# A change to a kernel

A Trainium2 kernel in Tile. Each change is traced through the code before it is run; then its result is given, and at the end why.

## The inputs

From the reference program:

~~~python
D_MODEL = 1024
BATCH = 1
SEQ = 128
DEPTH = 2
DEC_BATCH = 1
DEC_SEQ = 256
PAST_LEN = 128
GRID_W = 64
NA_HEADS = 8
NA_DH = 64
NA_ROWS = 8
NA_COLS = 16
NA_QCOL_BLOCK = 16
NA_KCOL_BLOCK = 32
DIFF_HEADS = 4
DIFF_DH = 64
RET_HEADS = 8
RET_DH = 64
RET_CHUNK = 128
LRU_WIDTH = 512
LRU_BLOCKS = 8
LRU_CONV = 4
LRU_C = 8.0
N_BRANCH = 4
BRANCH_W = 512
D_FF = 4 * D_MODEL
ROPE_BASE = 10000.0
QUERY_BLOCK = 128
EPS = 1e-6
NEG_INF = -1e30
NA_W = NA_HEADS * NA_DH
DIFF_QK_W = 2 * DIFF_HEADS * DIFF_DH
DIFF_V_W = DIFF_HEADS * 2 * DIFF_DH
RET_W = RET_HEADS * RET_DH
IN_WIDTHS = (NA_W, NA_W, NA_W, DIFF_QK_W, DIFF_QK_W, DIFF_V_W, RET_W, RET_W, RET_W, RET_W, LRU_WIDTH, LRU_WIDTH, N_BRANCH * D_MODEL)
IN_WIDTH = sum(IN_WIDTHS)
kernel_name = "hybrid_flow_backbone_ctx_prefix_step"
~~~

The reference program's inputs, by name, type and shape:

~~~text
x_prompt: float32 [1, 128, 1024]
x_sample: float32 [1, 256, 1024]
cache_na_k: float32 [1, 2, 8, 128, 64]
cache_na_v: float32 [1, 2, 8, 128, 64]
cache_diff_k: float32 [1, 2, 2, 4, 128, 64]
cache_diff_v: float32 [1, 2, 4, 128, 128]
state_ret_fwd: float32 [1, 2, 8, 64, 64]
state_ret_bwd: float32 [1, 2, 8, 64, 64]
state_lru_fwd: float32 [1, 2, 512]
state_lru_bwd: float32 [1, 2, 512]
c: float32 [1, 1024]
c_ctx: float32 [1024]
ada_w: float32 [2, 1024, 6144]
ada_b: float32 [2, 6144]
norm_mix_pre: float32 [2, 1024]
norm_mix_post: float32 [2, 1024]
norm_ffn_pre: float32 [2, 1024]
norm_ffn_post: float32 [2, 1024]
w_in: float32 [2, 1024, 10240]
na_rpb: float32 [2, 8, 15, 31]
diff_lq1: float32 [2, 64]
diff_lk1: float32 [2, 64]
diff_lq2: float32 [2, 64]
diff_lk2: float32 [2, 64]
diff_norm: float32 [2, 128]
ret_theta_fwd: float32 [2, 8]
ret_theta_bwd: float32 [2, 8]
ret_norm: float32 [2, 512]
lru_conv_w: float32 [2, 4, 512]
lru_conv_b: float32 [2, 512]
lru_wa_fwd: float32 [2, 8, 64, 64]
lru_ba_fwd: float32 [2, 512]
lru_wx_fwd: float32 [2, 8, 64, 64]
lru_bx_fwd: float32 [2, 512]
lru_lam_fwd: float32 [2, 512]
lru_wa_bwd: float32 [2, 8, 64, 64]
lru_ba_bwd: float32 [2, 512]
lru_wx_bwd: float32 [2, 8, 64, 64]
lru_bx_bwd: float32 [2, 512]
lru_lam_bwd: float32 [2, 512]
w_branch: float32 [2, 4, 512, 1024]
w_out: float32 [2, 1024, 1024]
mlp_w1: float32 [2, 1024, 4096]
mlp_w2: float32 [2, 4096, 1024]
~~~

## The kernel

This version passes the check below. Parts that the changes do not touch are left out, as marked.

~~~python
import math
from contextlib import ExitStack
import numpy as np
import concourse.bass as bass
import concourse.tile as tile
from concourse import mybir
from concourse._compat import with_exitstack
F32 = mybir.dt.float32
F32R = mybir.dt.float32r
AF = mybir.ActivationFunctionType
ALU = mybir.AluOpType
PSUM = bass.MemoryType.PSUM
DRAM = bass.MemoryType.DRAM
# ... lines 14 to 19 left out
C_ID, C_ROT, C_MASK, C_COS, C_SIN, C_REL, C_IO, C_ZF, C_ZB, C_END = (
    0, 128, 256, 320, 576, 832, 1216, 1472, 1473, 1474)
R_MIX, R_FFN, R_CB, R_CW, R_BAF, R_BXF, R_LF, R_BAB, R_BXB, R_LB, R_SF, R_SB, R_RN, R_DN, R_END = (
    0, 8, 16, 20, 36, 40, 44, 48, 52, 56, 60, 64, 68, 72, 73)
def shape_constants():
    t = np.zeros((128, C_END), np.float32)
# ... lines 26 to 33 left out
    kc = np.arange(64)[None, :]
    start = np.clip(qc - 8, 0, 48)
    t[:, C_MASK:C_MASK + 64] = np.where((kc >= start) & (kc < start + 16), 0.0, -1e30)
# ... lines 37 to 50 left out
def hybrid_flow_kernel(ctx: ExitStack, tc: tile.TileContext, I, O):
    nc = tc.nc
    cp = ctx.enter_context(tc.tile_pool(name="cp", bufs=1))
    wp = ctx.enter_context(tc.tile_pool(name="wp", bufs=1))
    sp = ctx.enter_context(tc.tile_pool(name="sp", bufs=1))
# ... lines 56 to 61 left out
    mm = nc.tensor.matmul
    BUFS = {"raw": 2, "wh": 3, "wl": 3}
    def wtile(shape, dt, tag):
        return wp.tile(shape, dt, tag=tag, name=tag, bufs=BUFS[tag])
    def stile(shape, tag, bufs, dt=F32):
        return sp.tile(shape, dt, tag=tag, name=tag, bufs=bufs)
    def ctile(tag):
        return stile([128, 392], tag, 4)
    def tmp():
        return stile([128, 392], "tmp", 9)
    def half():
        return stile([128, 512], "half", 4)
    def big():
        return stile([128, 1024], "big", 4)
    def small(n, tag="small", bufs=24):
        return stile([128, n], tag, bufs)
    def bank(tag="y"):
        return ps.tile([128, 512], F32, tag=tag, name=tag, bufs=6 if tag == "y" else 2)
# ... lines 80 to 86 stand in the diff
    def transpose(out, in_, n=128):
        nc.tensor.transpose(out, in_, ident[0:n, 0:n])
    condT = cp.tile([128, KT, 32], F32, name="condT")
    dve.memset(condT, 0.0)
    pt = bank()
    transpose(pt[:, 0:16], rp[0:16], 16)
    th = small(16)
# ... lines 94 to 97 left out
    mhalf = cp.tile([128, 8], F32, name="mhalf")
# ... lines 99 to 105 left out
    def x_src(l, t):
        if l == 0:
            return I["x_prompt"][0] if t == 0 else I["x_sample"][0, (t - 1) * 128:t * 128]
        return xscr[t * 128:(t + 1) * 128]
    xscr = dp.tile([NTOK, D], F32, name="xscr")
    def load_x(l):
        xs = []
        for t in range(3):
            x = big()
# ... lines 115 to 126 stand in the diff
                                ("lru_lam_bwd", R_LB, 4), ("state_lru_fwd", R_SF, 4), ("state_lru_bwd", R_SB, 4),
                                ("ret_norm", R_RN, 4), ("diff_norm", R_DN, 1)):
                s = I[n]
                s = s[0, l] if n.startswith("state") else s[l]
                if n == "lru_conv_w":
                    s = s.rearrange("i (r c) -> (i r) c", c=128)
# ... lines 133 to 145 stand in the diff
        for d, n in enumerate(("ret_theta_fwd", "ret_theta_bwd")):
            s = I[n]
            nc.scalar.dma_start(thv[:, :, d], bass.AP(tensor=s.tensor, offset=s.offset, ap=[[0, 128], [8, 2], [1, 8]]))
        dl = half().rearrange("p (i l c) -> p i l c", i=4, l=2)
        for i, n in enumerate(("diff_lq1", "diff_lk1", "diff_lq2", "diff_lk2")):
            s = I[n]
            nc.scalar.dma_start(dl[:, i], bass.AP(tensor=s.tensor, offset=s.offset, ap=[[0, 128], [64, 2], [1, 64]]))
# ... lines 153 to 159 left out
        for l in range(DEPTH):
            for d, row in enumerate((R_LF, R_LB)):
                lam = pps[l][:, row:row + 4]
# ... lines 163 to 189 left out
        lp = cp.tile([128, 48], F32, name="lp")
# ... lines 191 to 195 left out
        junk = tmp()[:, 0:64]
        for l in range(DEPTH):
            for c in range(2):
                dve.tensor_mul(junk, dl[:, 2 * c, l], dl[:, 2 * c + 1, l])
                dve.tensor_reduce(e2[:, 2 * l + c:2 * l + c + 1], junk, mybir.AxisListType.X, ALU.add)
        pool.tensor_tensor(e2, ec[:, 0:4], e2, op=ALU.pow)
        yield
        for l in range(DEPTH):
            pp = pps[l]
            li = 0.8 - 0.6 * math.exp(-0.3 * l)
            nlam = cp.tile([128, 1], F32, name=f"nlam{l}")
            dve.tensor_sub(nlam, e2[:, 2 * l + 1:2 * l + 2], e2[:, 2 * l:2 * l + 1])
            dve.tensor_scalar(nlam, nlam, -li, None, op0=ALU.add)
            hb = cp.tile([128, 24], F32, name=f"hb{l}")
            dve.tensor_scalar(hb, pp[:, R_BAF:R_BAF + 24], 0.5, None, op0=ALU.mult)
            dn = cp.tile([128, 1], F32, name=f"dn{l}")
            dve.tensor_scalar(dn, pp[:, R_DN:R_DN + 1], 1.0 - li, None, op0=ALU.mult)
            rn = cp.tile([128, 4], F32, name=f"rn{l}")
            dve.tensor_scalar(rn, pp[:, R_RN:R_RN + 4], 0.5, None, op0=ALU.mult)
            lg = lp[:, 16 * l:16 * l + 16].rearrange("p (d h) -> p d h", d=2)
            lgc = cp.tile([128, 2, 4], F32, name=f"lgc{l}")
            dve.tensor_copy(lgc[0:64], lg[0:64, :, 0::2])
            dve.tensor_copy(lgc[64:128], lg[64:128, :, 1::2])
            nlb = cp.tile([128, 8], F32, name=f"nlb{l}")
            dve.tensor_scalar(nlb, lg[:, 1], -1.0, None, op0=ALU.mult)
            zt = cp.tile([128, 8, 2], F32, name=f"zt{l}")
            for d, col in enumerate((C_ZF, C_ZB)):
                dve.tensor_scalar(zt[:, :, d], lg[:, d], cst[:, col:col + 1], None, op0=ALU.mult)
            act(zt, zt, AF.Exp)
# ... lines 225 to 234 stand in the diff
    LA = 2
    side, active, stream = [], [], []
    def add_load(src, view, pieces):
        ld = dict(src=src, view=view, pieces=[], raw=None, left=len(pieces))
        for sl, dims, fn, pre in pieces:
            ld["pieces"].append(dict(load=ld, sl=sl, dims=dims, fn=fn, pre=pre, op=None, whole=False))
        loads.append(ld)
    def issue_loads(n):
        while state["load"] < min(n, len(loads)):
            i = state["load"]
            if i >= BUFS["raw"] and loads[i - BUFS["raw"]]["left"]:
                break
            ld = loads[i]
            raw = wtile([128, 2048], F32, "raw")
            ld["raw"] = ld["view"](raw)
            nc.sync.dma_start(ld["raw"], ld["src"])
            state["load"] += 1
    def prepare(i):
        while state["split"] <= min(i, len(stream) - 1):
            p = stream[state["split"]]
            ld = p["load"]
            if ld["raw"] is None:
                issue_loads(state["load"] + 1)
# ... lines 258 to 261 left out
            else:
# ... lines 263 to 265 left out
                act(hi, s, AF.Copy)
# ... lines 267 to 270 left out
        issue_loads(len(loads))
    def later(gen, tag, gap=0, wait=2):
        side.append((state["slot"] + wait, gap, gen, tag))
    def step_side():
        while side and state["slot"] >= side[0][0] and state["slot"] - state["last"] >= side[0][1]:
            active.append(side.pop(0)[2:])
# ... lines 277 to 284 left out
    def run_stream():
        stream.extend(p for ld in loads for p in ld["pieces"])
        i = 0
        while i < len(stream):
            p = stream[i]
            prepare(i + LA)
            if p["pre"]:
                p["pre"]()
# ... lines 293 to 301 left out
        return (sp.tile([128, KT, NTOK], F32R, tag="hh", name="hh"), sp.tile([128, KT, NTOK], F32R, tag="hl", name="hl"))
    def halves(v):
        return v[:, 0:512], v[:, 512:1024]
    def sum_squares(parts, in_psum):
        ss = small(2)
        act(half(), parts[0], AF.Square, accum_out=ss[:, 0:1])
        if in_psum:
            act(half(), parts[1], AF.Square, accum_out=ss[:, 1:2])
        else:
            dve.scalar_tensor_tensor(half(), parts[1], 1.0, parts[1], op0=ALU.mult, op1=ALU.mult, accum_out=ss[:, 1:2])
# ... lines 312 to 318 left out
    def post_norm(x, t, y, G):
# ... lines 320 to 325 left out
        d = half()
# ... lines 327 to 329 left out
        d = half()
# ... lines 331 to 333 left out
    def pre_norm(x, t, H, AB, tag):
# ... lines 335 to 339 left out
        hh, hl = H
        xn = [half() for _ in range(2)]
        dve.tensor_scalar(xn[0], x[:, 0:512], r, None, op0=ALU.mult)
        act(xn[1], x[:, 512:1024], AF.Copy, scale=r)
        yield
        ps_ = [bank(tag) for _ in range(2)]
# ... lines 346 to 350 left out
        dst = slice(t * 128, (t + 1) * 128)
        for n in range(2):
            p = ps_[n]
            hf = half()
            for j in range(4):
                k = n * 4 + j
                s = slice(j * 128, (j + 1) * 128)
# ... lines 358 to 362 left out
            act(hh[:, n * 4:n * 4 + 4, dst], hv, AF.Copy)
            dve.tensor_sub(hl[:, n * 4:n * 4 + 4, dst], hv, hh[:, n * 4:n * 4 + 4, dst])
            yield
    def weave(gens, offsets, at, ended):
        alive = set(range(len(gens)))
        s = 0
        while alive:
            if s in at:
                at[s]()
            for g in sorted(alive):
                if s >= offsets[g] and next(gens[g], "end") == "end":
                    alive.remove(g)
                    if ended:
                        ended[g]()
            s += 1
    def until(g, n):
        for _ in range(n):
            next(g)
            yield
# ... lines 382 to 384 left out
    def add_ada(l, g, done, now):
        st = {}
        def start():
            br, pr = half(), half()
            dve.memset(br, 0.0)
            dve.memset(pr, 1.0)
            for q in range(2):
                nc.scalar.dma_start(br[q::32], I["ada_b"][l, g * 2048:(g + 1) * 2048].rearrange("(g c) -> g c", g=4))
                if g:
                    gain = I["norm_mix_post" if g == 1 else "norm_ffn_post"][l].rearrange("(g c) -> g c", g=2)
# ... lines 395 to 397 left out
        def piece(k):
            def fn(raw):
                if k == 0:
                    st["acc"] = bank()
                if k == (0 if now else KT - 3):
                    start()
                for c in range(4):
                    mm(st["acc"][32 * c:32 * c + 32], condT[:, k], raw[:, c * 512:(c + 1) * 512],
                       start=k == 0, stop=k == KT - 1, tile_position=(0, 32 * c))
                if k == KT - 1:
                    R = stile([128, 512], "R", 2) if g else half()
                    dve.tensor_add(R, st["acc"], st["br"])
                    dve.tensor_mul(R, R, st["pr"])
                    def finish():
                        p = bank()
                        for j in range(4):
                            transpose(p[:, j * 128:(j + 1) * 128], R[:, j * 128:(j + 1) * 128])
                        mod = stile([128, 4, 4, 2], "mod", 4)
# ... lines 416 to 420 left out
                    if now:
                        for _ in finish():
                            pass
                    else:
                        later(finish(), "ada")
            return fn
        for k in range(KT):
            src = I["ada_w"][l, k * 128:(k + 1) * 128, g * 2048:(g + 1) * 2048]
            add_load(src, lambda raw: raw, [(None, None, piece(k), None)])
    def scale_cols(mod, c0, pp, row):
        A = stile([128, KT, 2], "A", 2)
        sc = mod[:, c0:c0 + 2].rearrange("p g j q -> p (g j) q")
        for q in range(2):
            dve.scalar_tensor_tensor(A[:, :, q], sc[:, :, q], 1.0, pp[:, row:row + 8], op0=ALU.add, op1=ALU.mult)
        return A
    def gain_tiles(R, r0):
        G = []
        for q in range(2):
            g = []
            for n in range(2):
                t = stile([128, 512], "v", 6)
                s = R[r0 + 32 * n + q:r0 + 32 * n + q + 1, :]
                nc.sync.dma_start(t, bass.AP(tensor=s.tensor, offset=s.offset, ap=[list(s.ap[0]), [0, 128], [1, 512]]))
                g.append(t)
            G.append(g)
        return G
    def triple(p, pairs):
        n = len(pairs)
        for i, (ah, al, bh, bl) in enumerate(pairs):
            mm(p, ah, bh, start=i == 0, stop=False)
            mm(p, ah, bl, start=False, stop=False)
            mm(p, al, bh, start=False, stop=i == n - 1)
    def add_proj_cm(l, c0, n, H, evac, pre=None):
        def piece(i):
            def fn(hi, lo):
                p = bank("mm")[:, 0:NTOK]
# ... lines 457 to 460 left out
        for i in range(0, n, 2):
            src = I["w_in"][l][:, c0 + i * 128:c0 + i * 128 + 256].rearrange("(k p) c -> p k c", p=128)
            add_load(src, lambda raw: raw.rearrange("p (k c) -> p k c", k=KT),
                     [((lambda v, s=s: v[:, :, s * 128:(s + 1) * 128]),
                       (lambda t: t.rearrange("p (k c) -> p k c", k=KT)),
                       piece(i + s), pre if i + s == 0 else None) for s in range(2)])
    def add_proj_tm(l, c0, H, evac, pre=None):
        st = {}
        def part(kq, t, hi, lo):
            hh, hl = H()
            if kq == 0:
                st[t] = bank()
            tk = slice(t * 128, (t + 1) * 128)
            p = st[t]
            for kk in range(2):
                k = kq * 2 + kk
                mm(p, hh[:, k, tk], hi[:, kk], start=k == 0, stop=False)
                mm(p, hl[:, k, tk], hi[:, kk], start=False, stop=False)
                mm(p, hh[:, k, tk], lo[:, kk], start=False, stop=k == KT - 1)
# ... lines 480 to 486 left out
        for khalf in range(2):
            src = I["w_in"][l][khalf * 512:(khalf + 1) * 512, c0:c0 + 512].rearrange("(k p) c -> p k c", p=128)
            add_load(src, lambda raw: raw.rearrange("p (k c) -> p k c", k=4),
                     [((lambda v, s=s: v[:, 2 * s:2 * s + 2]), (lambda t: t.rearrange("p (k c) -> p k c", k=2)),
                       piece(khalf * 2 + s), pre if khalf + s == 0 else None) for s in range(2)])
        return part
    def add_layer(l):
        S = {}
        P = lambda k: LP[l][k]
        def vtile():
            return stile([128, 512], "v", 6)
        def heads(v, n):
            return v.rearrange("p (h d) -> p h d", h=n)
        def v_evac(name, out=None, n=8):
            S[name] = [None] * 3
            def ev(t, p):
                v = vtile()
                act(v, p, AF.Copy)
                S[name][t] = v
                if t == 0 and out is not None:
                    nc.scalar.dma_start(out.rearrange("h t d -> t h d"), heads(v, n))
            return ev
# ... lines 509 to 530 stand in the diff
            for j in range(4):
                transpose(p[:, j * 128:(j + 1) * 128], tiles[j][:, 0:128])
            ko = half()
            act(ko, p, AF.Copy)
            n = 8 // len(outs)
            for i, o in enumerate(outs):
                nc.scalar.dma_start(o, heads(ko[:, i * (512 // len(outs)):(i + 1) * (512 // len(outs))], n))
            yield
        def softmax_stats(sc, W):
            nm = small(1)
            dve.tensor_reduce(nm, sc, mybir.AxisListType.X, ALU.max, negate=True)
            e = tmp()[:, 0:W]
# ... lines 543 to 548 left out
        def rope(x):
            p = bank()[:, 0:256]
            mm(p, rot, x[:, 128:384], start=True, stop=True)
            a = tmp()[:, 0:256]
            pool.tensor_tensor(a, x[:, 128:384], cst[:, C_COS:C_COS + 256], op=ALU.mult)
            b = tmp()[:, 0:256]
            dve.tensor_mul(b, p, cst[:, C_SIN:C_SIN + 256])
            dve.tensor_add(x[:, 128:384], a, b)
        def rope_task(x):
            rope(x)
            yield
        def dq_evac(i, p):
# ... lines 561 to 566 stand in the diff
            act(t[:, 0:NTOK], p, AF.Copy)
            S["dk"][i] = t
# ... lines 569 to 575 stand in the diff
        def diff_head(h):
            pr, rb = h // 2, 64 * (h % 2)
            js = (pr, 2 + pr)
            rs = slice(rb, rb + 64)
            q = [S["dq"][j] for j in js]
            k = [S["dk"][j] for j in js]
            at = big()
            atv = at[:, 0:768].rearrange("p (b t c) -> p b t c", b=3, t=2)
# ... lines 584 to 590 left out
            def sample(t):
                er = []
                for c in range(2):
                    s = bank()[:, 0:384]
                    lq = q[c][rs, 128 + 128 * t:256 + 128 * t]
                    mm(s[:, 0:256], lq, k[c][rs, 128:384], start=True, stop=True)
                    mm(s[:, 256:384], lq, S["dctx"][0][rs, js[c]], start=True, stop=True)
                    er.append(softmax_stats(s, 384))
                return combine(er, 384)
            def put(a, t):
                p = bank()
                for b in range(3):
                    transpose(p[:, b * 128:(b + 1) * 128], a[:, b * 128:(b + 1) * 128])
                act(atv[:, :, t], p[:, 0:384].rearrange("p (b c) -> p b c", b=3), AF.Copy)
# ... lines 605 to 608 left out
            s = bank()
            er = []
            for c in range(2):
                mm(s[:, c * 128:(c + 1) * 128], q[c][rs, 0:128], k[c][rs, 0:128], start=True, stop=True)
            for c in range(2):
                er.append(softmax_stats(s[:, c * 128:(c + 1) * 128], 128))
            ap = combine(er, 128)
# ... lines 616 to 621 stand in the diff
            yield
            o = bank()[:, 0:384]
            hs = slice(h * 128, (h + 1) * 128)
            vs = [S["dv"][1], S["dv"][2], S["dctx"][1]]
            mm(o[:, 0:128], at[:, 768:896], S["dv"][0][:, hs], start=True, stop=True)
            for t in range(2):
                for b in range(3):
                    mm(o[:, 128 + t * 128:256 + t * 128], atv[:, b, t], vs[b][:, hs], start=b == 0, stop=b == 2)
            ss = small(3)
            for r in range(3):
                act(tmp()[:, 0:128], o[:, r * 128:(r + 1) * 128], AF.Square, accum_out=ss[:, r:r + 1])
            rr = rstd_(ss, 3, 128)
# ... lines 634 to 639 stand in the diff
                transpose(p[:, r * 128:(r + 1) * 128], on[:, r * 128:(r + 1) * 128])
            y = q[h % 2][:, 0:384]
            act(y, p, AF.Copy, scale=P("dn"))
            S["yB"][h] = y
            yield
        S["yB"] = [None] * 4
        S["yfree"] = True
        S["xd"], S["gg"], S["yD"] = [None] * 4, [None] * 4, [None] * 4
        NL = 386
        def lx_evac(j, p):
            xp = tmp()
# ... lines 651 to 653 left out
            act(xp[:, 1:129], p[:, 0:128], AF.Copy)
            act(xp[:, 131:387], p[:, 128:384], AF.Copy)
            xd = ctile("setB_x")
            cw = lambda i: P("pp")[:, R_CW + 4 * i + j:R_CW + 4 * i + j + 1]
            dve.tensor_scalar(xd[:, 0:NL], xp[:, 0:NL], cw(0), P("pp")[:, R_CB + j:R_CB + j + 1], op0=ALU.mult, op1=ALU.add)
            for i in range(1, 4):
                dve.scalar_tensor_tensor(xd[:, 0:NL], xp[:, i:NL + i], cw(i), xd[:, 0:NL], op0=ALU.mult, op1=ALU.add)
            S["xd"][j] = xd
        def lg_evac(j, p):
            g = ctile("setB_g")
            gv = g[:, 0:NTOK]
            act(gv, p, AF.Copy)
            a = tmp()[:, 0:NTOK]
            act(a, p, AF.Square)
            dve.tensor_scalar(a, a, 0.044715, 1.0, op0=ALU.mult, op1=ALU.add)
            pool.tensor_tensor(a, a, gv, op=ALU.mult)
            act(a, a, AF.Tanh, scale=GELU_C)
            dve.scalar_tensor_tensor(gv, a, 1.0, gv, op0=ALU.add, op1=ALU.mult)
            S["gg"][j] = g
# ... lines 673 to 688 stand in the diff
            for d in range(2):
                base = 12 * d
# ... lines 691 to 697 stand in the diff
                kl = P("kl")[:, d, j:j + 1]
                L, u = ths
                dve.tensor_scalar(L, L, kl, kl, op0=ALU.mult, op1=ALU.add)
                dve.scalar_tensor_tensor(u, u, 1.0, xd, op0=ALU.add, op1=ALU.mult)
                a = tmp()[:, 0:NL]
                act(a, L, AF.Exp)
                act(L, L, AF.Tanh)
                sq = tmp()[:, 0:NL]
                pool.tensor_tensor(sq, a, a, op=ALU.mult)
                dve.scalar_tensor_tensor(L, sq, 1.0, L, op0=ALU.add, op1=ALU.mult)
                A.append(a)
                U.append(u)
                Sq.append(L)
# ... lines 711 to 714 left out
            for d in range(2):
# ... lines 716 to 718 left out
                st = P("pp")[:, (R_SF, R_SB)[d] + j:(R_SF, R_SB)[d] + j + 1]
                for s, init in ((slice(0, 128), 0.0), (slice(130, 386), st)):
# ... lines 721 to 724 left out
                hs.append(h)
            pool.tensor_copy(hst[:, j:j + 1], hs[0][:, 127:128])
            pool.tensor_copy(hst[:, 4 + j:5 + j], hs[1][:, 0:1])
            gg = S["gg"][j]
            for s, o in ((slice(0, 128), slice(0, 128)), (slice(130, 386), slice(128, 384))):
                pool.tensor_tensor(hs[0][:, s], hs[0][:, s], hs[1][:, s], op=ALU.add)
                dve.scalar_tensor_tensor(gg[:, o], hs[0][:, s], 0.5, gg[:, o], op0=ALU.mult, op1=ALU.mult)
# ... lines 732 to 737 stand in the diff
                act(ho, p[0:8, 0:128], AF.Copy)
                nc.scalar.dma_start(O["lru_f"][0, l].rearrange("(r c) -> r c", c=128), ho[0:4])
                nc.scalar.dma_start(O["lru_b"][0, l].rearrange("(r c) -> r c", c=128), ho[4:8])
                yield
        S["rq"], S["rk"], S["sg"], S["yC"] = [None] * 4, [None] * 4, [None] * 4, [None] * 4
        def rg_evac(j, p):
            g = ctile("setA_g")
            gv = g[:, 0:NTOK]
            a = tmp()[:, 0:NTOK]
# ... lines 747 to 753 stand in the diff
        def rk_evac(j, p):
# ... lines 755 to 765 stand in the diff
        def ret_pair(j):
            q, k = S["rq"][j], S["rk"][j]
            v = S["rv"]
            Dm = []
            for hh in range(2):
                h = 2 * j + hh
                a = tmp()[:, 0:384]
                rel = cst[:, C_REL:C_REL + 384]
# ... lines 774 to 776 left out
                Dm.append(a)
            qx = []
            io = cst[:, C_IO:C_IO + 256]
            for d in range(2):
                e = tmp()[:, 0:256]
                act(e, io if d == 0 else io[:, ::-1], AF.Exp, scale=P("lgc")[:, d, j:j + 1])
                pool.tensor_tensor(e, e, q[:, 128:384], op=ALU.mult)
                qx.append(e)
            yield
            inn = []
            for hh in range(2):
                r = slice(64 * hh, 64 * hh + 64)
                b = big()
                p = bank()
                for m in range(2):
                    mm(p[:, m * 256:(m + 1) * 256], k[r, 128 + 128 * m:256 + 128 * m], q[r, 128:384], start=True, stop=True)
                dve.tensor_mul(b[:, 0:256], p[:, 0:256], Dm[hh][:, 128:384])
                dve.tensor_mul(b[:, 256:512], p[:, 256:512], Dm[hh][:, 0:256])
                inn.append(b)
            yield
            for hh in range(2):
                r = slice(64 * hh, 64 * hh + 64)
                p = bank()[:, 0:128]
                mm(p, k[r, 0:128], q[r, 0:128], start=True, stop=True)
                dve.tensor_mul(inn[hh][:, 512:640], p, Dm[hh][:, 128:256])
            p = bank()[:, 0:128]
            transpose(p, k[:, 0:128])
            kz = tmp()[:, 0:256].rearrange("p (h d c) -> p h d c", h=2, d=2)
# ... lines 805 to 810 stand in the diff
                hs = slice((2 * j + hh) * 64, (2 * j + hh) * 64 + 64)
                mm(o[:, hh * 64:hh * 64 + 64], inn[hh][:, 512:640], v[0][:, hs], start=True, stop=True)
            for t in range(2):
                oc = slice(128 + t * 128, 256 + t * 128)
                for d in range(2):
                    mm(o[:, oc], qx[d][:, t * 128:(t + 1) * 128], sbd[:, d, j], start=d == 0, stop=False)
                for hh in range(2):
                    hs = slice((2 * j + hh) * 64, (2 * j + hh) * 64 + 64)
                    for m in range(2):
                        mm(o[:, 128 + t * 128 + hh * 64:192 + t * 128 + hh * 64],
                           inn[hh][:, m * 256 + t * 128:m * 256 + t * 128 + 128], v[1 + m][:, hs],
                           start=False, stop=m == 1 and hh == 1)
            for hh in range(2):
                hs = slice((2 * j + hh) * 64, (2 * j + hh) * 64 + 64)
                mm(o[:, 384 + hh * 64:448 + hh * 64], kz[:, hh].rearrange("p d c -> p (d c)"), v[0][:, hs], start=True, stop=True)
            so = tmp()[:, 0:128]
            act(so, o[:, 384:512], AF.Copy)
            sq = tmp()[:, 0:384]
            act(sq, o[:, 0:384], AF.Square)
            ss = small(6)
            dve.tensor_reduce(ss, sq.rearrange("p (r c) -> p r c", r=6), mybir.AxisListType.X, ALU.add)
            rr = rstd_(ss, 6, 64)
            on = tmp()[:, 0:384]
            dve.tensor_tensor(on.rearrange("p (r c) -> p r c", r=6), o[:, 0:384].rearrange("p (r c) -> p r c", r=6),
                              rr[:, :, None].to_broadcast([128, 6, 64]), op=ALU.mult)
# ... lines 836 to 841 stand in the diff
            y = q[:, 0:384]
            dve.scalar_tensor_tensor(y, p, P("rn")[:, j:j + 1], S["sg"][j], op0=ALU.mult, op1=ALU.mult)
            S["yC"][j] = y
            yield
        S["nq"], S["nk"], S["yA"] = [None] * 4, [None] * 4, [None] * 4
        def backward(t):
            return t[:, 128:384].rearrange("p (r c) -> p r c", r=4)[:, :, ::-1]
        def nq_evac(i, p):
            t = ctile("setB_x")
# ... lines 851 to 862 stand in the diff
                later(S["split_yA"](), "yA")
# ... lines 864 to 878 stand in the diff
            def sample(t):
                es = []
                for hh in range(2):
                    r = slice(64 * hh, 64 * hh + 64)
                    s = bank()[:, 0:384]
                    lq = q[r, 128 + 128 * t:256 + 128 * t]
                    loc, cx = (slice(0, 256), slice(256, 384)) if t == 0 else (slice(128, 384), slice(0, 128))
                    mm(s[:, loc], lq, k[r, 128:384], start=True, stop=True)
# ... lines 887 to 893 stand in the diff
                    rr = small(1)
                    dve.reciprocal(rr, sm)
                    dve.tensor_scalar(z, z, rr, None, op0=ALU.mult)
                    es.append(z)
                return es
            def put(es, t):
                order = (0, 1, 2) if t == 0 else (2, 0, 1)
                for hh in range(2):
                    p = bank()
                    for c in range(3):
                        transpose(p[:, order[c] * 128:(order[c] + 1) * 128], es[hh][:, c * 128:(c + 1) * 128])
                    act(ptv[hh][:, :, t], p[:, 0:384].rearrange("p (b c) -> p b c", b=3), AF.Copy)
# ... lines 906 to 911 stand in the diff
            ep = []
            for hh in range(2):
                r = slice(64 * hh, 64 * hh + 64)
                s = bank()[:, 0:128]
                mm(s, q[r, 0:128], k[r, 0:128], start=True, stop=True)
                e, rr = softmax_stats(s, 128)
                dve.tensor_scalar(e, e, rr, None, op0=ALU.mult)
                ep.append(e)
# ... lines 920 to 925 stand in the diff
            for hh in range(2):
                act(pts[hh][:, 768:896], p[:, hh * 128:(hh + 1) * 128], AF.Copy)
            yield
            o = bank()[:, 0:384]
            vs = [S["nv"][1], S["nv"][2], vc]
            hsl = [slice((2 * j + hh) * 64, (2 * j + hh) * 64 + 64) for hh in range(2)]
            for hh in range(2):
                mm(o[64 * hh:64 * hh + 64, 0:128], S["nv"][0][:, hsl[hh]], pts[hh][:, 768:896],
                   start=True, stop=True, tile_position=(0, 64 * hh))
            for b in range(3):
                for hh in range(2):
                    mm(o[64 * hh:64 * hh + 64, 128:384], vs[b][:, hsl[hh]], ptv[hh][:, b].rearrange("p t c -> p (t c)"),
                       start=b == 0, stop=b == 2, tile_position=(0, 64 * hh))
            y = q[:, 0:384]
            act(y[:, 0:128], o[:, 0:128], AF.Copy)
            act(backward(q), o[:, 128:384].rearrange("p (r c) -> p r c", r=4), AF.Copy)
            S["yA"][j] = y
            yield
        acc, th = {}, {}
        def gate_evac(i, p):
            t = stile([128, NTOK], "th", 4)
            act(t, p, AF.Tanh, scale=0.5)
            th[i] = t
        def split_m(d):
            mh, ml = S["M"]
            act(mh[:, d], acc[d], AF.Copy, scale=0.5)
            dve.scalar_tensor_tensor(ml[:, d], acc[d], 0.5, mh[:, d], op0=ALU.mult, op1=ALU.subtract)
        def add_gate_branch(bi, ykey, first, last):
            Y = {}
            def split_y(j):
                yh, yl = stile([128, NTOK], "yh", 4, F32R), stile([128, NTOK], "yl", 4, F32R)
                act(yh, S[ykey][j], AF.Copy)
                dve.tensor_sub(yl, S[ykey][j], yh)
                Y["h"].append(yh)
                Y["l"].append(yl)
# ... lines 961 to 971 left out
            def piece(dd):
                def fn(hi, lo):
                    for s in range(2):
                        d = 2 * dd + s
                        p = bank("mm")[:, 0:NTOK]
                        c = slice(s * 128, (s + 1) * 128)
                        triple(p, [(hi[:, k, c], lo[:, k, c], Y["h"][k], Y["l"][k]) for k in range(4)])
                        if first:
                            acc[d] = stile([128, NTOK], "acc", 8)
# ... lines 981 to 993 left out
            for dq in range(2):
                add_proj_cm(l, 6144 + bi * 1024 + dq * 512, 4, H, lambda i, p, dq=dq: gate_evac(dq * 4 + i, p))
                src = I["w_branch"][l, bi][:, dq * 512:(dq + 1) * 512].rearrange("(k p) c -> p k c", p=128)
# ... lines 997 to 1001 left out
        def out_mm(k, t, hi, lo):
            mh, ml = S["M"]
            tk = slice(t * 128, (t + 1) * 128)
            for n in range(2):
                p, c = S["y"][t][n], slice(n * 512, (n + 1) * 512)
                mm(p, mh[:, k, tk], hi[:, c], start=k == 0, stop=False)
                mm(p, ml[:, k, tk], hi[:, c], start=False, stop=False)
                mm(p, mh[:, k, tk], lo[:, c], start=False, stop=k == KT - 1)
        def add_out():
            def piece(k):
                def fn(hi, lo):
                    if k == 0:
                        S["y"] = [[bank() for _ in range(2)] for _ in range(3)]
# ... lines 1015 to 1017 left out
            def first():
                S["X"] = load_x(l)
                S["G"] = gain_tiles(G[(l, 1)][0], 0)
                S["A2"] = scale_cols(G[(l, 2)][1], 0, pps[l], R_FFN)
                S["B2"] = G[(l, 1)][1][:, 2:4].rearrange("p g j q -> p (g j) q")
            for k in range(0, KT, 2):
                src = I["w_out"][l][k * 128:(k + 2) * 128].rearrange("(k p) c -> p k c", p=128)
# ... lines 1025 to 1027 left out
            tail = loads[-1]["pieces"][0]
            tail["whole"], tail["fn"] = True, out_tail
        def out_tail(i):
# ... lines 1031 to 1035 left out
            up_p = [bank("mm") for _ in range(2)]
# ... lines 1037 to 1039 left out
            gens = [chain(post_norm(S["X"][t], t, S["y"][t], S["G"]),
                          pre_norm(S["X"][t], t, S["H2"], (S["A2"], S["B2"]), "y")) for t in range(3)]
            weave(gens, (0, 3, 6), {6: lambda: prepare(i + 3)},
                  {0: lambda: ups(slice(0, 128)), 1: lambda: None, 2: lambda: ups(slice(128, 384))})
# ... lines 1044 to 1046 left out
            S["z"] = [[bank() for _ in range(2)] for _ in range(3)]
# ... lines 1048 to 1052 left out
        def up_evac(f, p):
            p = p[:, 0:NTOK]
            r = tmp()[:, 0:NTOK]
            act(r, p, AF.Relu)
            dve.tensor_mul(r, r, p)
            sh = stile([128, NTOK], "yh", 4, F32R)
            sl = stile([128, NTOK], "yl", 4, F32R)
            act(sh, r, AF.Copy)
            dve.tensor_sub(sl, r, sh)
            s_[f] = (sh, sl)
        def down_mm(f, t, hi, lo):
            sh, sl = s_[f]
            tk = slice(t * 128, (t + 1) * 128)
            for n in range(2):
                p, c = S["z"][t][n], slice(n * 512, (n + 1) * 512)
                mm(p, sh[:, tk], hi[:, c], start=f == 0, stop=False)
                mm(p, sl[:, tk], hi[:, c], start=False, stop=False)
                mm(p, sh[:, tk], lo[:, c], start=False, stop=f == 31)
        def add_mlp():
            def up(f):
                def fn(hi, lo):
                    p = bank("mm")
                    up_mm(p, slice(0, NTOK), hi, lo)
# ... lines 1076 to 1082 left out
            for f in range(0, 32, 2):
                src = I["mlp_w1"][l][:, f * 128:f * 128 + 256].rearrange("(k p) c -> p k c", p=128)
# ... lines 1085 to 1087 left out
                src = I["mlp_w2"][l][f * 128:f * 128 + 256].rearrange("(k p) c -> p k c", p=128)
                add_load(src, lambda raw: raw.rearrange("p (k c) -> p k c", k=2),
                         [((lambda v, s=s: v[:, s]), (lambda t: t), down(f + s), None) for s in range(2)])
            tail = loads[-1]["pieces"][0]
            tail["whole"], tail["fn"] = True, mlp_tail
        def mlp_tail(i):
# ... lines 1094 to 1098 left out
            if nxt is None:
                def out(t):
                    dst = O["y_p"][0] if t == 0 else O["y_s"][0, (t - 1) * 128:t * 128]
                    nc.sync.dma_start(dst, S["X"][t])
                weave([post_norm(S["X"][t], t, S["z"][t], S["G2"]) for t in range(3)], (0, 3, 6), {},
                      {t: (lambda t=t: out(t)) for t in range(3)})
                return 2
            H = nxt["S"]["H"] = hl_tiles()
            nxt["S"]["hst"] = stile([128, 8], "hst", 2)
            A, B = mix_cols(l + 1)
            def save(t):
                nc.scalar.dma_start(xscr[t * 128:(t + 1) * 128], S["X"][t])
# ... lines 1111 to 1114 left out
            gens = [chain(post_norm(S["X"][t], t, S["z"][t], S["G2"]),
                          pre_norm(S["X"][t], t, H, (A, B), "mm"), save(t)) for t in range(3)]
            weave(gens, (0, 3, 6), {6: lambda: prepare(i + 4)}, {t: (lambda t=t: first(t)) for t in range(3)})
# ... lines 1118 to 1128 left out
        add_gate_branch(1, "yB", True, False)
# ... lines 1130 to 1133 left out
        add_proj_cm(l, col(0), 4, H, nq_evac)
        add_proj_cm(l, col(1), 4, H, nk_evac)
        add_gate_branch(2, "yC", False, False)
        add_gate_branch(0, "yA", False, True)
        add_out()
        n_mixer = len(loads)
        add_mlp()
# ... lines 1141 to 1147 stand in the diff
        return scale_cols(mod, 2, pps[l], R_MIX), mod[:, 0:2].rearrange("p g j q -> p (g j) q")
    def ada(l, g, now=False):
        def done(R, mod):
            G[(l, g)] = (R, mod)
        add_ada(l, g, done, now)
    def take(f, *a):
        n = len(loads)
        r = f(*a)
        out = loads[n:]
        del loads[n:]
        return r, out
    ada(0, 0, True)
    start_at = len(loads)
    for l in range(DEPTH):
        ad = []
        for ll, g in ((l, 1), (l, 2), (l + 1, 0)):
            if ll < DEPTH:
                ad += take(ada, ll, g)[1]
        lay, body = take(add_layer, l)
        lay["n_mixer"] -= len(loads)
        layers.append(lay)
        for i, ld in enumerate(body):
            loads.append(ld)
# ... lines 1171 to 1183 stand in the diff
                layers[0]["first"](kq, t, *stream[i + kq]["op"])
        weave(early, (0, 2, 4), {}, {t: (lambda t=t: first(t)) for t in range(3)})
        later(stage_params(), "par", 0, 0)
        return 3
    p0 = loads[start_at]["pieces"][0]
    p0["whole"], p0["fn"] = True, start
    run_stream()
_INS = ['x_prompt', 'x_sample', 'cache_na_k', 'cache_na_v', 'cache_diff_k', 'cache_diff_v', 'state_ret_fwd',
        'state_ret_bwd', 'state_lru_fwd', 'state_lru_bwd', 'c', 'c_ctx', 'ada_w', 'ada_b', 'norm_mix_pre',
# ... lines 1193 to 1201 left out
def kernel(**inputs):
# ... lines 1203 to 1206 left out
    for name in _INS + ["const"]:
        a = shape_constants() if name == "const" else np.ascontiguousarray(inputs[name])
# ... lines 1209 to 1215 left out
    return tuple(np.asarray(r.results[0][f"out_{name}"]) for name, _ in _OUTS)
~~~

## The check

Each version is built for the chip and then run in the instruction-level simulator with its race detector on. The run must end, and the outputs must be finite and agree with the reference within bounds. A version can fail by a data race, a semaphore race, a deadlock, NaN or inf, wrong values, a read of memory that it has not written, or a refusal by the build. The simulator fills memory that was never written with NaN and refuses most reads of bytes that still belong to an earlier tile. Tile gives a tile its slot at its first write; tiles of one tag take their slots in the order in which the code first writes them, while other ready work may be reordered; a deadlock over slots is found when the kernel is built.

## Change 1, to the kernel above

~~~diff
--- before.py
+++ after.py
@@ -80,7 +80,7 @@
     cst = cp.tile([128, C_END], F32, name="cst")
     ident = cst[:, C_ID:C_ID + 128]
     rot = cst[:, C_ROT:C_ROT + 128]
-    rp = stile([16, 128], "rows", 2)
+    rp = half()[0:16, 0:128]
     nc.sync.dma_start(rp[0:8], I["c_ctx"].rearrange("(r c) -> r c", c=128))
     nc.sync.dma_start(rp[8:16], I["c"].rearrange("o (r c) -> (o r) c", c=128))
     nc.sync.dma_start(cst[:, 0:128], I["const"][:, 0:128])
@@ -115,12 +115,10 @@
             nc.sync.dma_start(x, x_src(l, t))
             xs.append(x)
         return xs
-    X = load_x(0)
-    nc.scalar.dma_start(cst[:, 128:C_END], I["const"][:, 128:C_END])
     def stage_rows():
         pps = []
         for l in range(DEPTH):
-            r = stile([R_END, 128], "rows", 2)
+            r = tmp()[0:R_END, 0:128]
             for n, row, cnt in (("norm_mix_pre", R_MIX, 8), ("norm_ffn_pre", R_FFN, 8), ("lru_conv_b", R_CB, 4),
                                 ("lru_conv_w", R_CW, 16), ("lru_ba_fwd", R_BAF, 4), ("lru_bx_fwd", R_BXF, 4),
                                 ("lru_lam_fwd", R_LF, 4), ("lru_ba_bwd", R_BAB, 4), ("lru_bx_bwd", R_BXB, 4),
@@ -133,13 +131,14 @@
                 else:
                     s = s.rearrange("(r c) -> r c", c=128)
                 nc.scalar.dma_start(r[row:row + cnt], s)
-            p = bank()
-            transpose(p[:, 0:R_END], r, R_END)
-            pp = cp.tile([128, R_END], F32, name=f"pp{l}")
-            act(pp, p[:, 0:R_END], AF.Copy)
-            pps.append(pp)
+            pps.append((r, cp.tile([128, R_END], F32, name=f"pp{l}")))
         return pps
+    def turn_rows(r, pp):
+        p = bank()
+        transpose(p[:, 0:R_END], r, R_END)
+        act(pp, p[:, 0:R_END], AF.Copy)
     def stage_params():
+        turn_rows(*rows[1])
         scr = tmp()
         thb = scr[:, 0:48]
         thv = thb[:, 0:32].rearrange("p (l d h) -> p l d h", l=2, d=2)
@@ -225,10 +224,10 @@
             LP[l].update(nlam=nlam, hb=hb, dn=dn, rn=rn, lg=lg, nlb=nlb, lgc=lgc, zt=zt,
                          kl=lp[:, 32 + 8 * l:40 + 8 * l].rearrange("p (d j) -> p d j", d=2))
             yield
-    lw = [cp.tile([128, 4, 128], F32, name=f"lw{i}") for i in range(2)]
     sbd = cp.tile([128, 2, 4, 128], F32, name="sbd")
-    bia = [cp.tile([128, 640], F32, name=f"bia{i}") for i in range(2)]
-    for z in (*lw, sbd, *bia):
+    bia = [cp.tile([128, 640], F32, name=f"bia{i}") for i in range(4)]
+    pool.memset(sbd, 0.0)
+    for z in bia:
         pool.memset(z, 0.0)
     loads = []
     state = dict(load=0, split=0, slot=0, last=-100)
@@ -509,22 +508,25 @@
         def load_ctx(kname, vname, comps):
             kr = half()
             if comps:
-                nc.sync.dma_start(kr.rearrange("p (c h d) -> p c h d", c=2, h=4)[:, 0], I[kname][0, l, 0].rearrange("h t d -> t h d"))
-                nc.sync.dma_start(kr.rearrange("p (c h d) -> p c h d", c=2, h=4)[:, 1], I[kname][0, l, 1].rearrange("h t d -> t h d"))
+                nc.scalar.dma_start(kr.rearrange("p (c h d) -> p c h d", c=2, h=4)[:, 0], I[kname][0, l, 0].rearrange("h t d -> t h d"))
+                nc.scalar.dma_start(kr.rearrange("p (c h d) -> p c h d", c=2, h=4)[:, 1], I[kname][0, l, 1].rearrange("h t d -> t h d"))
                 vh = 4
             else:
-                nc.sync.dma_start(heads(kr, 8), I[kname][0, l].rearrange("h t d -> t h d"))
+                nc.scalar.dma_start(heads(kr, 8), I[kname][0, l].rearrange("h t d -> t h d"))
                 vh = 8
             vc = stile([128, 512], "vctx", 1)
-            nc.sync.dma_start(heads(vc, vh), I[vname][0, l].rearrange("h t d -> t h d"))
+            nc.scalar.dma_start(heads(vc, vh), I[vname][0, l].rearrange("h t d -> t h d"))
+            return kr, vc
+        def ctx_task(key, kname, vname, comps):
+            kr, vc = load_ctx(kname, vname, comps)
+            for _ in range(4):
+                yield
             p = bank()
             for j in range(4):
                 transpose(p[:, j * 128:(j + 1) * 128], kr[:, j * 128:(j + 1) * 128])
             kc = stile([128, 4, 128], "kctx", 1)
             act(kc, p.rearrange("p (j c) -> p j c", j=4), AF.Copy)
-            return kc, vc
-        def ctx_task(key, kname, vname, comps):
-            S[key] = load_ctx(kname, vname, comps)
+            S[key] = kc, vc
             yield
         def key_out(tiles, outs):
             p = bank()
@@ -561,6 +563,9 @@
             t = ctile("setA_q")
             act(t[:, 0:NTOK], p, AF.Copy, scale=0.125)
             S["dq"][i] = t
+            if i == 0:
+                lru_load()
+                later(ctx_task("dctx", "cache_diff_k", "cache_diff_v", True), "yB", 0, 0)
             later(rope_task(t), "yB")
         def dk_evac(i, p):
             t = ctile("setA_k")
@@ -569,7 +574,6 @@
             later(rope_task(t), "yB")
             if i == 3:
                 later(key_out(S["dk"], [O["df_k"][0, l, c].rearrange("h t d -> t h d") for c in range(2)]), "yB")
-                later(ctx_task("dctx", "cache_diff_k", "cache_diff_v", True), "yB")
                 for h in range(4):
                     later(diff_head(h), "yB", 2 if h else 1)
                 later(S["split_yB"](), "yB")
@@ -616,6 +620,7 @@
             put(a0, 0)
             yield
             put(a1, 1)
+            yield
             p = bank()
             transpose(p[:, 0:128], ap)
             act(at[:, 768:896], p[:, 0:128], AF.Copy)
@@ -634,6 +639,7 @@
             on = tmp()[:, 0:384]
             dve.tensor_tensor(on.rearrange("p (r c) -> p r c", r=3), o.rearrange("p (r c) -> p r c", r=3),
                               rr[:, :, None].to_broadcast([128, 3, 128]), op=ALU.mult)
+            yield
             yield
             p = bank()[:, 0:384]
             for r in range(3):
@@ -673,16 +679,12 @@
             later(lru_tile(j), "yD", 2)
             if j == 3:
                 later(S["split_yD"](), "yD")
-        def lru_load(j):
-            w = lw[j % 2]
+        def lru_w(m):
+            return bia[m][:, 128:384].rearrange("p (j e) -> p j e", j=4)
+        def lru_load():
             for m, n in enumerate(("lru_wa_fwd", "lru_wx_fwd", "lru_wa_bwd", "lru_wx_bwd")):
-                for hh in range(2):
-                    r = slice(64 * hh, 64 * hh + 64)
-                    nc.sync.dma_start(w[r, m, r], I[n][l, 2 * j + hh])
+                nc.scalar.dma_start(lru_w(m), I[n][l].rearrange("(j q) d e -> (q d) j e", q=2))
         def lru_tile(j):
-            lru_load(j)
-            yield
-            w = lw[j % 2]
             xd = S["xd"][j][:, 0:NL]
             hst = S["hst"]
             A, U, Sq = [], [], []
@@ -691,7 +693,9 @@
                 ths = []
                 for m in range(2):
                     p = bank()[:, 0:NL]
-                    mm(p, w[:, 2 * d + m], xd, start=True, stop=True)
+                    w = lru_w(2 * d + m)
+                    for r in (slice(0, 64), slice(64, 128)):
+                        mm(p[r], w[r, j], xd[r], start=True, stop=True, tile_position=(r.start, r.start))
                     th = tmp()[:, 0:NL]
                     act(th, p, AF.Tanh, scale=0.5, bias=P("hb")[:, base + 4 * m + j:base + 4 * m + j + 1])
                     ths.append(th)
@@ -732,6 +736,7 @@
             S["yD"][j] = gg[:, 0:NTOK]
             yield
             if j == 3:
+                yield
                 p = bank()
                 transpose(p[0:8, 0:128], hst)
                 ho = stile([8, 128], "ho", 1)
@@ -747,7 +752,14 @@
             act(a, p, AF.Tanh, scale=0.5)
             dve.scalar_tensor_tensor(gv, a, 1.0, p, op0=ALU.add, op1=ALU.mult)
             S["sg"][j] = gv
+            if j == 0:
+                for d, n in enumerate(("state_ret_fwd", "state_ret_bwd")):
+                    for hh in range(2):
+                        r = slice(64 * hh, 64 * hh + 64)
+                        nc.scalar.dma_start(sbd[r, d, :, r], I[n][0, l, hh::2].rearrange("j d e -> d j e"))
         def rq_evac(j, p):
+            if j == 0:
+                later(ctx_task("nctx", "cache_na_k", "cache_na_v", False), "yA", 0, 0)
             t = ctile("setA_q")
             act(t[:, 0:NTOK], p, AF.Copy)
             S["rq"][j] = t
@@ -755,11 +767,6 @@
             t = ctile("setA_k")
             act(t[:, 0:NTOK], p, AF.Copy, scale=0.125)
             S["rk"][j] = t
-            if j == 0:
-                for d, n in enumerate(("state_ret_fwd", "state_ret_bwd")):
-                    for hh in range(2):
-                        r = slice(64 * hh, 64 * hh + 64)
-                        nc.sync.dma_start(sbd[r, d, :, r], I[n][0, l, hh::2].rearrange("j d e -> d j e"))
             later(ret_pair(j), "yC", 2)
             if j == 3:
                 later(S["split_yC"](), "yC")
@@ -805,6 +812,7 @@
             for hh in range(2):
                 for d in range(2):
                     dve.tensor_scalar(kz[:, hh, d], p[:, hh * 64:hh * 64 + 64], P("zt")[:, 2 * j + hh, d:d + 1], None, op0=ALU.mult)
+            yield
             yield
             o = bank()
             for hh in range(2):
@@ -836,6 +844,7 @@
             nc.scalar.dma_start(O["ret_f"][0, l, 2 * j:2 * j + 2].rearrange("h d e -> d h e"), heads(so[0:64], 2))
             nc.scalar.dma_start(O["ret_b"][0, l, 2 * j:2 * j + 2].rearrange("h d e -> d h e"), heads(so[64:128], 2))
             yield
+            yield
             p = bank()[:, 0:384]
             for r in range(3):
                 transpose(p[:, r * 128:(r + 1) * 128], on[:, r * 128:(r + 1) * 128])
@@ -851,12 +860,13 @@
             act(t[:, 0:128], p[:, 0:128], AF.Copy, scale=0.125)
             act(backward(t), p[:, 128:384].rearrange("p (r c) -> p r c", r=4), AF.Copy, scale=0.125)
             S["nq"][i] = t
+            if i == 0:
+                na_bias(0)
+                na_bias(1)
         def nk_evac(i, p):
             t = ctile("setB_g")
             act(t[:, 0:NTOK], p, AF.Copy)
             S["nk"][i] = t
-            if i == 0:
-                later(ctx_task("nctx", "cache_na_k", "cache_na_v", False), "yA")
             later(na_pair(i), "yA", 3 if i else 1)
             if i == 3:
                 later(key_out(S["nk"], [O["na_k"][0, l].rearrange("h t d -> t h d")]), "yA")
@@ -864,15 +874,16 @@
         def na_bias(j):
             rpb = I["na_rpb"]
             for hh in range(2):
-                b = bia[hh][:, 128:512]
+                b = bia[2 * (j % 2) + hh][:, 128:512]
                 for par in range(2):
                     off = rpb.offset + ((l * 8 + 2 * j + hh) * 15 + 5 - par) * 31 - 48
-                    nc.sync.dma_start(b[64 * par:64 * par + 64].rearrange("p (j c) -> p j c", j=6),
-                                      bass.AP(tensor=rpb.tensor, offset=off, ap=[[1, 64], [31, 6], [1, 64]]))
-                bv = b.rearrange("p (j c) -> p j c", j=6)
+                    nc.scalar.dma_start(b[64 * par:64 * par + 64].rearrange("p (j c) -> p j c", j=6),
+                                        bass.AP(tensor=rpb.tensor, offset=off, ap=[[1, 64], [31, 6], [1, 64]]))
+        def na_pair(j):
+            bj = bia[2 * (j % 2):2 * (j % 2) + 2]
+            for hh in range(2):
+                bv = bj[hh][:, 128:512].rearrange("p (j c) -> p j c", j=6)
                 pool.tensor_tensor(bv, bv, cst[:, None, C_MASK:C_MASK + 64].to_broadcast([128, 6, 64]), op=ALU.add)
-        def na_pair(j):
-            na_bias(j)
             q, k = S["nq"][j], S["nk"][j]
             kc, vc = S["nctx"]
             yield
@@ -887,7 +898,7 @@
                     mm(s[:, cx], lq, kc[r, j], start=True, stop=True)
                     z = tmp()[:, 0:384]
                     nm = small(1)
-                    bb = bia[hh][:, 256:640] if t == 0 else bia[hh][:, 0:384]
+                    bb = bj[hh][:, 256:640] if t == 0 else bj[hh][:, 0:384]
                     dve.tensor_tensor_reduce(z, s, bb, -1.0, 3e38, ALU.add, ALU.min, nm)
                     sm = small(1)
                     act(z, z, AF.Exp, scale=-1.0, bias=nm, accum_out=sm)
@@ -906,6 +917,8 @@
             e0 = sample(0)
             yield
             e1 = sample(1)
+            if j < 2:
+                na_bias(j + 2)
             pts = [big() for _ in range(2)]
             ptv = [b[:, 0:768].rearrange("p (b t c) -> p b t c", b=3, t=2) for b in pts]
             yield
@@ -920,6 +933,7 @@
             put(e0, 0)
             yield
             put(e1, 1)
+            yield
             p = bank()
             for hh in range(2):
                 transpose(p[:, hh * 128:(hh + 1) * 128], ep[hh])
@@ -1141,7 +1155,8 @@
         return dict(S=S, first=first, n_mixer=n_mixer)
     G = {}
     layers = []
-    pps = stage_rows()
+    rows = stage_rows()
+    pps = [pp for _, pp in rows]
     LP = [dict(pp=pp) for pp in pps]
     def mix_cols(l):
         mod = G[(l, 0)][1]
@@ -1171,13 +1186,19 @@
             if 4 <= i < lay["n_mixer"] - 6 and ad:
                 loads.append(ad.pop(0))
         assert not ad
+    issue_loads(2)
+    X = load_x(0)
+    nc.sync.dma_start(cst[:, 128:C_END], I["const"][:, 128:C_END])
     S0 = layers[0]["S"]
     S0["H"] = hl_tiles()
     S0["hst"] = stile([128, 8], "hst", 2)
     AB = []
     early = [pre_norm(X[t], t, S0["H"], AB, "mm" if t == 2 else "y") for t in range(3)]
-    weave([until(g, 4) for g in early], (0, 1, 2), {}, None)
+    def early_norm():
+        weave([until(g, 4) for g in early], (0, 1, 2), {}, None)
+    loads[4]["pieces"][0]["pre"] = early_norm
     def start(i):
+        turn_rows(*rows[0])
         AB.extend(mix_cols(0))
         def first(t):
             for kq in range(3):
~~~

### Trace

1. Hunks in order.
- `rp` moves from tag "rows" to `half()`.
- `load_x(0)` and the second `cst` load move to just before the early norms.
- `stage_rows` stages its rows in `tmp()`. `turn_rows` transposes later, called in `start` for layer 0 and in `stage_params` for layer 1.
- `lw` is dropped. `bia` grows to four tiles, which also hold LRU weights in columns 128:384.
- Context loads move to the scalar queue, start earlier, and transpose four yields later.
- LRU gates become two 64-row matmuls into one bank.
- `sbd` loads move to `rg_evac`. NA biases are prefetched into alternating pairs.
- Yields are added. `issue_loads(2)` comes first, and the early norms become the `pre` of `loads[4]`.

2. `rp` and the rows. `rp` is rows 0:8 and 8:16, both written by DMA before `transpose(pt[:, 0:16], rp[0:16], 16)`. For `r`, the counts run 0, 8, 16, 20, 36, ... 72, 73, so rows 0:73 by 128 columns are all written, which is exactly what `transpose(p[:, 0:R_END], r, R_END)` reads. Two of nine tmp slots are held: `rows[0]` until `start`, `rows[1]` until the first line of `stage_params`. No tmp allocation in the printed pieces before those points comes near seven more.

3. Is `pp` read before it is written? `mix_cols(0)` reads `pps[0]` through `scale_cols`, and `turn_rows(*rows[0])` stands one line above it. `stage_params` reads `pps[l]` after `turn_rows(*rows[1])`. `rows` and `pps` are bound before `run_stream()`. The generators run inside that call, so the names exist.

4. Does anything printed read `cst` beyond column 128 before its new load? `rot` is only a slice there, the transposes use `ident`, and mask, cosine and decay columns are read inside `na_pair`, `rope`, `ret_pair` and `stage_params`, traced later. `issue_loads(2)` fills raw slots 0 and 1 from `loads[0]` and `loads[1]`, within BUFS 2.

5. Early norms under `loads[4]`. `ada(0, 0, True)` makes loads 0 to 7 with one piece each, so the `pre` runs at k=4, with `br` and `pr` already holding two half slots until k=7. Can the other two starve? Token tile 0 takes junk, junk (dead at once), then `xn[0]`, `xn[1]`. Tile 2's junk waits for tile 0's transposes, which need only banks. None of the holders needs a further half to be released. At k=7 `R = half()` takes one once those drain, and `br` and `pr` die with it.
Banks of tag "y": `acc` 1, tiles 0 and 1 hold 4, and `finish()` needs 1, making 6 of 6. Tile 2 uses both "mm" banks, which ada never asks for. `turn_rows` in `start` comes after `acc` and the finish bank have been read.

6. LRU weights: `bia[m][:, 128:384]` is 256 columns, viewed j=4 by e=64. The source `"(j q) d e -> (q d) j e"` has q stride 4096, equal to 64 times the d stride 64, so it merges. Partition 64q+d, slot j holds block 2j+q. `w[r, j]` with r = 0:64 gives block 2j, and with r = 64:128 block 2j+1: the same blocks the old zero-padded tile held. No off-diagonal zero is needed, since each product contracts 64 rows only.

7. Those two matmuls: `mm(p[r], w[r, j], xd[r], ..., tile_position=(r.start, r.start))`. First trip: rows 0:64, columns 0:64, position (0, 0), output partitions 0:64. Second: (64, 64), output 64:128. Positions match the operands' starts, and 386 fp32 is 1544 bytes, inside one bank. Both have `start=True`. By the Trainium skill's PSUM page, `first_mm` clears only the quadrants written, so neither disturbs the other's bits.
Collision? That page quotes a guide warning that different row tiles may not access one bank at the same time, and a Tile rule gives each row tile its own PSUM tile. Yet the measured collision is in one bank × quadrant. Here the quadrants are {0,1} and {2,3}, and the column tiles differ too. Every other row-sliced pair in the printed code uses a bank per half, so this access is new. It stays a residual risk, not a shown fault. The ACT `Tanh` reads the bank after both writes.

8. Does `na_bias` overwrite LRU weights still needed? `nq_evac` i=0 writes all four `bia[...][:, 128:512]`. Branch 1 is `first` and branch 0 `last`, with 2 and 0 printed after the nq loads, so branch 3 lies in the omitted lines before nq. Its `split_yD` is queued after all four `lru_tile`s, and its gate needs their result. In layer 1, `lru_load` comes at dq i=0, after layer 0's NA reads.

9. NA trips. Pairs 0 and 1 use `bia[0:2]` and `bia[2:4]`, written at nq. Pair 0's third step traces `sample(1)`, then `na_bias(2)` into `bia[0:2]`; pair 2 adds its mask at least six slots after pair 0 starts, by the gap of 3. Pairs 2 and 3 write no further bias. The DMA covers 128:512 completely (6×64), replacing weight bytes; columns 0:128 and 512:640 keep the memset zero. `tensor_tensor` on the pool has SBUF operands only.

10. Contexts. `kctx` and `vctx` have one slot each. `nctx` is queued at rq i=0, after branch 1, whose gate needs the diff heads' result, so diff reads lie before it. `dctx` is queued at dq i=0 and is ready five steps on; heads start after dk i=3. `kr` holds one half meanwhile. With `br`, `pr` and, when g is 0, `R`, that makes at most four, and none waits for a fifth.

11. `sbd` writes come in `rg_evac`, and `ret_pair` reads them in its fifth step. The position of the rg projection is left out; `S["sg"][j]` must exist by the seventh step. Only the two diagonal blocks are written, the rest staying zero from `pool.memset(sbd, 0.0)`.

12. Added yields and slots. In `ret_pair`, at the slot where pair 0 is at step 5, pair 1 at 3 and pair 2 at 1: `on` 1, pair 1 `qx` 2 and `kz` 1, pair 2 four, making 8 of 9, with room for one evacuation scratch. `inn` of two pairs is 4 of 4 bigs, and pair 0 frees its two at step 5, before pair 2 asks at slot 6. NA holds at most about 6 tmps; a diff head's `at` overlaps with one neighbour.

13. Weighing: no printed line leads to a certain fault. The riskiest new access is the pair of row-tile writes into one bank, closed as far as it goes by the outputs `p[r]`, which lie in disjoint quadrants. Next is the shared `bia`, closed by branch 3 preceding nq. The forecast is a pass; a bank conflict reported for step 7 would be the likeliest failure, a slot deadlock after that.

Verdict before the run: it passes the check (chance of passing: 69 in 100).

### Result

The version passed the check.

## Why change 1 passed

A near version deadlocked:

~~~text
DeadlockException: Deadlock detected!
Tile half_175 (needed by I-176, InstActivation from kernel.py::306) is waiting for a slot of tag 'half' (without tag= or offset=, a tile's tag is its name) of pool 'sp' (bufs=4); all of that tag's slots are held by half_113, half_144, half_145, half_97.
Tile raw_250 (needed by I-251, InstDMACopy from kernel.py::249) is waiting for a slot of tag 'raw' (without tag= or offset=, a tile's tag is its name) of pool 'wp' (bufs=2); all of that tag's slots are held by raw_166, raw_172.
If the tiles on a line above must be live at the same time, raise bufs= for their tag or give some of them another tag.
  line 1234, in kernel: with tile.TileContext(nc) as tc:
~~~

From that version to this one:

~~~diff
--- before.py
+++ after.py
@@ -119,5 +119,5 @@
         pps = []
         for l in range(DEPTH):
-            r = half()[0:R_END, 0:128]
+            r = tmp()[0:R_END, 0:128]
             for n, row, cnt in (("norm_mix_pre", R_MIX, 8), ("norm_ffn_pre", R_FFN, 8), ("lru_conv_b", R_CB, 4),
                                 ("lru_conv_w", R_CW, 16), ("lru_ba_fwd", R_BAF, 4), ("lru_bx_fwd", R_BXF, 4),
~~~

The place most easily broken is where the parameter rows wait. `stage_rows` only fills them by DMA. `turn_rows(*rows[0])` runs in the last `start(i)` and `turn_rows(*rows[1])` in `stage_params`, so both tiles stay live across the opening ada loads and `early_norm`.

This version writes `r = tmp()[0:R_END, 0:128]`, which takes two of nine "tmp" slots. The near version wrote `half()`, a tag with four. The pieces of `ada(0, 0, True)` call their own `start()`, inside `add_ada`, at k=0, so `br` and `pr` hold two halves until the k=7 evacuation. Two rows plus these fill the tag.

The message shows the result: half_175, needed by an InstActivation, waits while half_97, half_113, half_144 and half_145 hold all four slots. Likely these are the two rows, `br` and `pr`, and the waiter is a norm's `act(half(), parts[0], AF.Square, ...)`. The rows free only in `start(i)` and `stage_params`, which come after the ada loads, and `br` and `pr` only after the k=7 matmuls. Those matmuls need later raw tiles; the message has raw_250 waiting on two held raw slots, likely behind the stuck norm.

With the rows in "tmp", two halves remain for the norm's junk tiles and `xn`. The message states the slot rule; the counts come from the code. Tile found the near version's cycle while building, so nothing reached a chip.

The trace in hindsight. Steps 2 and 5 decided it: step 2 put the rows in two of nine tmp slots, and step 5 found `br` and `pr` holding two of four halves while the norms work in the rest.

Step 5 is too broad in "None of the holders needs a further half to be released": it holds for the norms' halves, not for `br` and `pr`. `br` is read by `dve.tensor_add(R, st["acc"], st["br"])`, and `R` is itself a half when g is 0. So `br` and `pr` need one more half to be freed; the norms' halves supply it, as the step's next sentence implies.

Steps 8 and 11 leaned on left-out lines, for branch 3 and the rg projection. The pass settles their order in the simulator, and the slot counts of step 12. It settles nothing about the chip for step 7's row tiles in one bank: not run.

To carry over. When a change makes a staged tile live longer, count at each later allocation of its tag every tile still held that is freed only by work that itself waits for that allocation, and compare that count with `bufs`.
